# A change to a kernel

A Trainium2 kernel in Tile. Each change is traced through the code before it is run; then its result is given, and at the end why.

## The inputs

From the reference program:

~~~python
D_MODEL = 1024
BATCH = 1
SEQ = 512
DEPTH = 1
GRID_W = 64
HEAD_DIM = 64
N_Q_HEADS = 8
N_KV_HEADS = 2
GQA_GROUP = N_Q_HEADS // N_KV_HEADS
ATTN_W = N_Q_HEADS * HEAD_DIM
KV_W = N_KV_HEADS * HEAD_DIM
Q_BLOCK = 128
ROPE_THETA = 10000.0
SSD_HEAD_DIM = 64
SSD_HEADS = 8
SSD_W = SSD_HEADS * SSD_HEAD_DIM
SSD_GROUPS = 2
HEADS_PER_GROUP = SSD_HEADS // SSD_GROUPS
D_STATE = 64
D_CONV = 7
CONV_CH = SSD_W + 2 * SSD_GROUPS * D_STATE
CHUNK = 128
SPLIT_SIZES = (ATTN_W, KV_W, KV_W, SSD_W, CONV_CH, 2 * SSD_HEADS, 2 * D_MODEL)
IN_PROJ = sum(SPLIT_SIZES)
N_EXPERT_GROUPS = 4
EXPERTS_PER_GROUP = 4
N_EXPERTS = N_EXPERT_GROUPS * EXPERTS_PER_GROUP
TOP_K_IN_GROUP = 2
D_EXPERT = 512
EPS = 1e-6
kernel_name = "hybrid_gqa_ssd_hiermoe_block"
_drawn_inputs = setup_inputs
def setup_inputs(seed: int = 0) -> dict:
    key = jax.random.key(seed)
    ks = jax.random.split(key, 24)
    f32 = jnp.float32
    L = DEPTH
    def nrm(k, shape, fan_in):
        return jax.random.normal(k, shape, f32) * (fan_in ** -0.5)
    def gain(k, shape):
        return 1.0 + 0.02 * jax.random.normal(k, shape, f32)
    dt0 = jnp.exp(jax.random.uniform(ks[9], (L, 2, SSD_HEADS), f32, math.log(1e-3), math.log(1e-1)))
    dt_bias = dt0 + jnp.log(-jnp.expm1(-dt0))
    return {
        "x": jax.random.normal(ks[0], (BATCH, SEQ, D_MODEL), f32),
        "norm_mix_w": gain(ks[1], (L, D_MODEL)),
        "w_in": nrm(ks[2], (L, D_MODEL, IN_PROJ), D_MODEL),
        "b_gate": 0.02 * jax.random.normal(ks[3], (L, 2 * D_MODEL), f32),
        "q_norm_w": gain(ks[4], (L, HEAD_DIM)),
        "k_norm_w": gain(ks[5], (L, HEAD_DIM)),
        "w_attn_o": nrm(ks[6], (L, ATTN_W, D_MODEL), ATTN_W),
        "conv_w": nrm(ks[7], (L, D_CONV, CONV_CH), D_CONV),
        "conv_b": 0.02 * jax.random.normal(ks[8], (L, CONV_CH), f32),
        "dt_bias": dt_bias,
        "a_log": jnp.log(jax.random.uniform(ks[10], (L, 2, SSD_HEADS), f32, 1.0, 16.0)),
        "d_skip": 1.0 + 0.1 * jax.random.normal(ks[11], (L, SSD_HEADS), f32),
        "ssd_norm_w": gain(ks[12], (L, SSD_W)),
        "w_ssd_o": nrm(ks[13], (L, SSD_W, D_MODEL), SSD_W),
        "w_out": nrm(ks[14], (L, D_MODEL, D_MODEL), D_MODEL),
        "norm_ffn_w": gain(ks[15], (L, D_MODEL)),
        "w_router_group": nrm(ks[16], (L, D_MODEL, N_EXPERT_GROUPS), D_MODEL),
        "b_router_group": 0.01 * jax.random.normal(ks[17], (L, N_EXPERT_GROUPS), f32),
        "w_router_expert": nrm(ks[18], (L, D_MODEL, N_EXPERTS), D_MODEL),
        "b_router_expert": 0.01 * jax.random.normal(ks[19], (L, N_EXPERTS), f32),
        "w1": nrm(ks[20], (L, N_EXPERTS, D_MODEL, D_EXPERT), D_MODEL),
        "w3": nrm(ks[21], (L, N_EXPERTS, D_MODEL, D_EXPERT), D_MODEL),
        "w2": nrm(ks[22], (L, N_EXPERTS, D_EXPERT, D_MODEL), D_EXPERT),
    }
def setup_inputs(seed=0):
    import zlib
    import numpy as np
    out = dict(_drawn_inputs(seed))
    spreads = {}
    factors = {'b_gate': 4.849,
     'q_norm_w': 8.0,
     'k_norm_w': 8.0,
     'norm_ffn_w': 2.86,
     'b_router_group': 4.088,
     'b_router_expert': 8.0}
    for name, (base, spread) in spreads.items():
        noise = np.random.default_rng([zlib.crc32(name.encode()), seed]).standard_normal(out[name].shape)
        drawn = base * np.exp(spread * noise) if base else spread * noise
        out[name] = __import__('jax').numpy.asarray(drawn.astype(out[name].dtype))
    for name, factor in factors.items():
        out[name] = (out[name] * factor).astype(out[name].dtype)
    return out
~~~

## The kernel

This version passes the check below. Parts that the changes do not touch are left out, as marked.

~~~python
import math
from contextlib import ExitStack
import numpy as np
import concourse.bass as bass
import concourse.tile as tile
from concourse import mybir
from concourse._compat import with_exitstack
F32 = mybir.dt.float32
F32R = mybir.dt.float32r
BF16 = mybir.dt.bfloat16
I32 = mybir.dt.int32
AF = mybir.ActivationFunctionType
# ... lines 13 to 15 left out
P = 128
S = 512
D = 1024
NT = S // P
KD = D // P
NH = 8
HD = 64
NE = 16
DE = 512
EPS = 1e-6
C_ID, C_TF, C_TB, C_TS, C_IO = 0, 128, 256, 384, 512
C_TOK = 640
C_TC = 644
# ... lines 29 to 36 stand in the diff
R_CW, R_CB, R_BG, R_SN, R_N = 32, 74, 80, 96, 100
def constants():
    c = np.zeros((P, C_N), np.float32)
    p = np.arange(P)
    c[:, C_ID:C_ID + P] = np.eye(P)
    c[:, C_TF:C_TF + P] = p[:, None] <= p[None, :]
    c[:, C_TB:C_TB + P] = p[:, None] >= p[None, :]
    c[:, C_TS:C_TS + P] = p[:, None] < p[None, :]
# ... lines 45 to 49 left out
    tok = np.arange(S)
# ... lines 51 to 56 left out
    c[:, C_COS:C_COS + 256] = cos.reshape(NT, P, HD).transpose(1, 0, 2).reshape(P, 256)
    c[:, C_SIN:C_SIN + 256] = sin.reshape(NT, P, HD).transpose(1, 0, 2).reshape(P, 256)
    return c
@with_exitstack
def tile_block(ctx: ExitStack, tc: tile.TileContext, x, norm_mix_w, w_in, b_gate, q_norm_w, k_norm_w,
               w_attn_o, conv_w, conv_b, dt_bias, a_log, d_skip, ssd_norm_w, w_ssd_o, w_out,
               norm_ffn_w, w_router_group, b_router_group, w_router_expert, b_router_expert,
               w1, w3, w2, consts, out):
    nc = tc.nc
    V, A, T, G = nc.vector, nc.scalar, nc.tensor, nc.gpsimd
    x, out = x[0], out[0]
    ctx.enter_context(tc.manual_schedule(engines={nc.sync.engine}))
    cp = ctx.enter_context(tc.tile_pool(name="cp", bufs=1))
# ... lines 70 to 94 stand in the diff
            V.tensor_tensor(a, y, y, op=ALU.mult)
            V.scalar_tensor_tensor(a, a, -0.5, v, op0=ALU.mult, op1=ALU.mult)
            V.scalar_tensor_tensor(y, a, 1.5, y, op0=ALU.add, op1=ALU.mult)
    def split(hi, lo, src):
        A.activation(hi, src, AF.Copy)
        V.tensor_tensor(lo, src, hi.bitcast(F32), op=ALU.subtract)
    def wsplit(raw, k, n, nm):
        hi = whl.tile([P, 1024], F32R, tag="hi", name=nm + "_h")[:, :k * n].rearrange("p (k n) -> p k n", k=k)
        lo = whl.tile([P, 1024], F32R, tag="lo", name=nm + "_l")[:, :k * n].rearrange("p (k n) -> p k n", k=k)
        with tc.high_priority(HP):
            split(hi, lo, raw)
        return hi, lo
    def piece(k, n, nm, parts):
        raw = rawp.tile([P, 1024], F32, tag="raw", name=nm + "_r")[:, :k * n].rearrange("p (k n) -> p k n", k=k)
        for (a, b, s) in parts:
            nc.sync.dma_start(raw[:, :, a:b], s)
        return wsplit(raw, k, n, nm)
    def mm3(ps, lh, ll, rh, rl, first, last):
# ... lines 113 to 127 stand in the diff
    iota = cst[:, C_IO:C_IO + P]
    identr = cp.tile([P, P], F32R, name="identr")
    V.tensor_copy(identr, ident)
    ones = cp.tile([P, P], F32, name="ones")
    G.memset(ones, 1.0)
    rows = cp.tile([P, P], F32, name="rows")
    G.memset(rows, 0.0)
    dsk = cp.tile([4, 2], F32, name="dsk")
# ... lines 136 to 140 left out
    V.tensor_copy(rows[0:4, :].rearrange("p (h q) -> p h q", h=2), dsk.unsqueeze(2).to_broadcast([4, 2, 64]))
    pc = cp.tile([P, R_N], F32, name="pc")
    prm = cp.tile([P, 180], F32, name="prm")
    for a, b, s in ((0, 16, dt_bias), (16, 32, a_log), (32, 96, q_norm_w), (96, 160, k_norm_w),
                    (160, 164, b_router_group), (164, 180, b_router_expert)):
        s = s[0] if len(s.shape) == 2 else s[0].rearrange("a b -> (a b)")
        G.dma_start(prm[:, a:b], s.partition_broadcast(P))
# ... lines 148 to 155 stand in the diff
        v = tiny.tile([P, 1], F32, tag="vv", name=nm + "_v")
        V.tensor_scalar(v, ss, 1.0 / D, EPS, op0=ALU.mult, op1=ALU.add)
        r = tiny.tile([P, 1], F32, tag="rr", name=nm + "_rs")
        rsqrt(r, v, 1, nm)
        V.scalar_tensor_tensor(h, xt, r, wrow, op0=ALU.mult, op1=ALU.mult)
    pst = bank("tp", "pst")
# ... lines 162 to 168 stand in the diff
            for j in range(4):
                T.transpose(pt[:, j * P:(j + 1) * P], h[:, (kb * 4 + j) * P:(kb * 4 + j + 1) * P], ident)
            split(hTh[kb][:, :, t * P:(t + 1) * P], hTl[kb][:, :, t * P:(t + 1) * P],
                  pt.rearrange("p (k s) -> p k s", k=4))
    w_in_v = w_in[0].rearrange("(k p) f -> p k f", p=P)
    def proj_chan(c0, nm, evac):
        banks = [bank("mm", "%s_b%d" % (nm, j)) for j in range(2)]
        for kh in range(2):
            wh, wl = piece(4, 256, "%s_w%d" % (nm, kh), [(0, 256, w_in_v[:, kh * 4:kh * 4 + 4, c0:c0 + 256])])
            for j in range(2):
                for k in range(4):
                    mm3(banks[j], wh[:, k, j * P:(j + 1) * P], wl[:, k, j * P:(j + 1) * P],
                        hTh[kh][:, k, :], hTl[kh][:, k, :], kh + k == 0, kh + k == 4)
        for j in range(2):
            evac(j, banks[j])
    def proj_tok(cols, n, kn, nm, evac, banks_):
        for k0, k1 in zip(kn[:-1], kn[1:]):
            wh, wl = piece(k1 - k0, n, "%s_w%d" % (nm, k0),
                           [(a, b, w_in_v[:, k0:k1, c0:c0 + b - a]) for a, b, c0 in cols])
            for t in range(NT):
                for kk in range(k0, k1):
                    ts_ = slice(t * P, (t + 1) * P)
                    mm3(banks_[t], hTh[kk // 4][:, kk % 4, ts_], hTl[kk // 4][:, kk % 4, ts_],
# ... lines 192 to 205 stand in the diff
            A.activation(xc(m), u_[:, 0:S], AF.Identity,
                         scale=pc[:, R_CW + m:R_CW + m + 1], bias=pc[:, R_CB + m:R_CB + m + 1])
            for q in range(1, 7):
                i = R_CW + q * 6 + m
# ... lines 210 to 224 stand in the diff
    dt, da, An, wend, etot = [t64(n).rearrange("p (c d h) -> p c d h", c=NT, d=2)
                              for n in ("dt", "da", "An", "wend", "etot")]
# ... lines 227 to 233 stand in the diff
    V.reciprocal(r, r)
    V.tensor_tensor(s_, u, r, op=ALU.mult)
    V.tensor_tensor(z_, s_, s_, op=ALU.mult)
    V.tensor_scalar(pl, z_, 1.0 / 17, None, op0=ALU.mult)
    for n in (15, 13, 11, 9, 7, 5, 3):
        V.scalar_tensor_tensor(pl, pl, 1.0 / n, z_, op0=ALU.add, op1=ALU.mult)
    V.scalar_tensor_tensor(pl, pl, 1.0, s_, op0=ALU.add, op1=ALU.mult)
    V.tensor_scalar(u, dr2, 0.0, None, op0=ALU.max)
    V.scalar_tensor_tensor(fl(dt), pl, 2.0, u, op0=ALU.mult, op1=ALU.add)
    aexp = t64("aexp", 16)
    A.activation(aexp, prm[:, 16:32], AF.Exp)
    V.scalar_tensor_tensor(da.rearrange("p c d h -> p c (d h)"), dt.rearrange("p c d h -> p c (d h)"), -1.0,
                           aexp.unsqueeze(1).to_broadcast([P, NT, 16]), op0=ALU.mult, op1=ALU.mult)
    pa = bank("sc", "pa")
# ... lines 248 to 251 left out
        V.tensor_copy(An[:, :, d, :], pa[:, d * 32:(d + 1) * 32].rearrange("p (c h) -> p c h", h=8))
    A.activation(fl(etot), pa[:, 64:128], AF.Exp)
    V.tensor_tensor(fl(wend), pa[:, 64:128], fl(An), op=ALU.subtract)
    A.activation(wend, wend, AF.Exp)
    V.tensor_tensor(wend, wend, dt, op=ALU.mult)
    pat = bank("sc", "pat")
    T.transpose(pat[:64, :P], fl(An), ident)
# ... lines 259 to 267 stand in the diff
    pt = bank("tp", "pbt")
# ... lines 269 to 282 stand in the diff
        for g in range(2):
            st = bank("sc", "st%d_%d" % (c, g))
            for d in range(2):
                T.matmul(st[d * 64:(d + 1) * 64, :256], lhsT=B_tok[:, c, g * 64:(g + 1) * 64],
                         rhs=xw[:, d, g * 4:g * 4 + 4, :].rearrange("p h q -> p (h q)"), start=True, stop=True)
            A.activation(St[:, c, g * 256:(g + 1) * 256], st[:, :256], AF.Copy)
    V.memset(Sa[0:64, 0, :], 0.0)
    V.memset(Sa[64:128, 3, :], 0.0)
    for lo_, cur, nxt in ((0, 0, 1), (64, 3, 2), (0, 1, 2), (64, 2, 1), (0, 2, 3), (64, 1, 0)):
        sl = slice(lo_, lo_ + 64)
        d = lo_ // 64
        if (d == 0 and cur == 0) or (d == 1 and cur == 3):
            V.tensor_copy(Sa[sl, nxt, :], St[sl, cur, :])
        else:
            V.tensor_tensor(Sa[sl, nxt, :].rearrange("p (h q) -> p h q", q=64),
# ... lines 298 to 313 stand in the diff
            gs_ = slice(g * 64, (g + 1) * 64)
            cs = slice(c * P, (c + 1) * P)
            pcb = bank("sc", "pcb" + un)
            T.matmul(pcb[:, :P], lhsT=BC[gs_, 0, cs], rhs=BC[gs_, 1, cs], start=True, stop=True)
# ... lines 318 to 324 stand in the diff
                                 bias=An[:, c, d, g * 4 + hh:g * 4 + hh + 1])
            A.activation(seg, seg, AF.Exp, scale=-1.0)
            for d in range(2):
                for hh in range(4):
# ... lines 329 to 337 stand in the diff
            for hh in range(4):
                h = g * 4 + hh
                o = py[(h % 2) * 64:(h % 2) * 64 + 64, (h // 2) * P:(h // 2 + 1) * P]
                T.matmul(o, lhsT=x_tok[:, c, h * 64:(h + 1) * 64], rhs=M[:, hh, :], start=True, stop=False)
                T.matmul(o, lhsT=Sa[:, c, h * 64:(h + 1) * 64], rhs=E2[:, hh, :], start=False, stop=True)
# ... lines 343 to 373 stand in the diff
        wv = w_.rearrange("p (a b c) -> p a b c", a=2, b=2)
        wo = wsw[:, j, :].rearrange("p (a b c) -> p a b c", a=2, b=2)
# ... lines 376 to 394 stand in the diff
            src = qv[:, a:a + n, :].rearrange("p h (e b c) -> p h e b c", e=2, b=2)
            dst = t1.rearrange("p (h e b c) -> p h e b c", e=2, b=2, c=16)[:, a:a + n]
            wsv = ws[:, j, t, :].rearrange("p (e b c) -> p e b c", e=2, b=2)
            for b in range(2):
                for e in range(2):
                    V.tensor_tensor(dst[:, :, e, b, :], src[:, :, e, 1 - b, :],
                                    wsv[:, e, b, :].unsqueeze(1).to_broadcast([P, n, 16]), op=ALU.mult)
            V.tensor_tensor(qv[:, a:a + n, :], qv[:, a:a + n, :],
                            wc[:, j, t, :].unsqueeze(1).to_broadcast([P, n, HD]), op=ALU.mult)
        V.tensor_tensor(qkr[t], qkr[t], t1, op=ALU.add)
    ksh = b4("ksh", F32R, "p (g s) -> p g s", g=2)
    ksl = b4("ksl", F32R, "p (g s) -> p g s", g=2)
    def pair_split(dst, src):
        A.activation(dst[:, :, 0, :], src, AF.Copy)
        V.tensor_tensor(dst[:, :, 1, :], src, dst[:, :, 0, :].bitcast(F32), op=ALU.subtract)
    def head_t(tiles, j, nm):
        pt = psp.tile([P, 512], F32R, tag="tp", name=nm)
# ... lines 412 to 415 left out
    for t in range(NT):
        k_ = b2("kd%d" % t, F32R, "p (g j a d) -> p g j a d", g=2, j=2, a=2)
        src = qkr[t][:, 512:640].rearrange("p (g d) -> p g d", g=2)
        for a_ in range(2):
            A.activation(k_[:, :, 0, a_, :], src, AF.Copy)
        for a_ in range(2):
            V.tensor_tensor(k_[:, :, 1, a_, :], src, k_[:, :, 0, 0, :].bitcast(F32), op=ALU.subtract)
        kd.append(k_.rearrange("p g j a d -> p (g j) a d"))
# ... lines 424 to 431 stand in the diff
        if h % 4 == 0:
            qd = []
            for t in range(NT):
                q_ = b2("qd%d_%d" % (h, t), F32R, "p (h a d) -> p h a d", h=4, a=2)
                pair_split(q_, qkr[t][:, h * HD:(h + 4) * HD].rearrange("p (h d) -> p h d", d=HD))
# ... lines 437 to 443 stand in the diff
            for q2 in range(2):
                qt = 2 * qh + q2
                un = "%d_%d" % (h, qt)
                sc = bank("sc", "sc" + un)
                ql = qs[:, qt * P:(qt + 1) * P]
                T.matmul(sc, lhsT=ql, rhs=ksh[:, kv, :], start=True, stop=False)
                T.matmul(sc, lhsT=ql, rhs=ksl[:, kv, :], start=False, stop=True)
                nm = tiny.tile([P, 1], F32, tag="nm", name="nm" + un)
                V.tensor_reduce(nm, sc, axis=AX.X, op=ALU.max, negate=True)
                pr_ = b2("pr" + un)
                sm = tiny.tile([P, 1], F32, tag="sm", name="sm" + un)
                A.activation(pr_, sc, AF.Exp, bias=nm, accum_out=sm)
                V.reciprocal(sm, sm)
                if NORM_ACT:
                    A.activation(pr_, pr_, AF.Copy, scale=sm)
                else:
                    V.tensor_scalar(pr_, pr_, sm, None, op0=ALU.mult)
                pt = bank("tp", "ppt" + un)
# ... lines 462 to 465 left out
            for kt in range(NT):
                o = po[:, qh * 256:(qh + 1) * 256]
                T.matmul(o, lhsT=v_s[:, kt, kv, :], rhs=PTh[:, kt, :], start=(kt == 0), stop=False)
                T.matmul(o, lhsT=v_s[:, kt, kv, :], rhs=PTl[:, kt, :], start=False, stop=(kt == NT - 1))
        hb = (h % 2) * 64
        if h % 2 == 0:
            ar = b2("ar%d" % h)
        tm = b2("tm%d" % h)[0:64, :]
        A.activation(tm, po[64:128, :], AF.Copy)
# ... lines 475 to 481 stand in the diff
            A.activation(gat[m // 4][:, m % 4, :], bk, AF.Identity, bias=pc[:, R_BG + m:R_BG + m + 1])
# ... lines 483 to 490 stand in the diff
        wah, wal = piece(4, 256, "wa%d" % b, [(0, 256, wa_v[:, :, b * 256:(b + 1) * 256])])
        wsh, wsl = piece(4, 256, "wo%d" % b, [(0, 256, wo_v[:, :, b * 256:(b + 1) * 256])])
        for j in range(2):
            m = 2 * b + j
            js = slice(j * P, (j + 1) * P)
            pA = bank("mm", "pA%d" % m)
            for k in range(4):
                mm3(pA, wah[:, k, js], wal[:, k, js], attT_h[:, k, :], attT_l[:, k, :], k == 0, k == 3)
            pS = bank("mm", "pS%d" % m)
            for k in range(4):
                mm3(pS, wsh[:, k, js], wsl[:, k, js], ssdT_h[:, k, :], ssdT_l[:, k, :], k == 0, k == 3)
            ga, gs = gat[m // 4][:, m % 4, :], gat[2 + m // 4][:, m % 4, :]
            V.tensor_tensor(ga, ga, pA, op=ALU.mult)
# ... lines 504 to 509 stand in the diff
    mk = cp.tile([P, NT, NE], F32, name="mk")
    mkb = cp.tile([P, NT, NE], BF16, name="mkb")
    cw = cp.tile([P, NT, NE], F32, name="cw")
    rev = cp.tile([P, 4], F32, name="rev")
    V.tensor_scalar(rev, iota[:, 0:4], -1.0, 4.0, op0=ALU.mult, op1=ALU.add)
    onb = cp.tile([P, P], BF16, name="onb")
    tsb = cp.tile([P, P], BF16, name="tsb")
    V.memset(onb, 1.0)
    V.tensor_copy(tsb, cst[:, C_TS:C_TS + P])
    def first_max(val, tg, nm):
        mx = tiny.tile([P, 1], F32, tag=tg + "mx", name=nm + "mx")
        V.reduce_max(mx, val, axis=AX.X)
        o = tiny.tile([P, 4], F32, tag=tg + "oh", name=nm + "oh")
        V.scalar_tensor_tensor(o, val, mx, rev, op0=ALU.is_equal, op1=ALU.mult)
        bst = tiny.tile([P, 1], F32, tag=tg + "bst", name=nm + "bst")
        V.reduce_max(bst, o, axis=AX.X)
        V.tensor_scalar(o, o, bst, None, op0=ALU.is_equal)
        return mx, o
    def softmax4(val, tg, nm):
        nmx = tiny.tile([P, 1], F32, tag=tg + "nmx", name=nm + "nmx")
        V.tensor_reduce(nmx, val, axis=AX.X, op=ALU.max, negate=True)
        e = tiny.tile([P, 4], F32, tag=tg + "e", name=nm + "e")
        sm = tiny.tile([P, 1], F32, tag=tg + "sm", name=nm + "sm")
        A.activation(e, val, AF.Exp, bias=nmx, accum_out=sm)
        V.reciprocal(sm, sm)
# ... lines 535 to 542 stand in the diff
                T.transpose(pt[:, j * P:(j + 1) * P], h2[:, (kb * 4 + j) * P:(kb * 4 + j + 1) * P], ident)
            split(hh_[:, kb * 4:kb * 4 + 4, :], hl_[:, kb * 4:kb * 4 + 4, :], pt.rearrange("p (k s) -> p k s", k=4))
        pl_ = bank("sc", "plg%d" % t)
        for k in range(KD):
            mm3(pl_[:20, :P], wr_h[:, k, :], wr_l[:, k, :], hh_[:, k, :], hl_[:, k, :], k == 0, k == KD - 1)
        lgT = tiny.tile([20, P], F32, tag="lgT", name="lgT%d" % t)
        V.tensor_copy(lgT, pl_[:20, :P])
        plt_ = bank("sc", "plt%d" % t)
        T.transpose(plt_[:, :20], lgT, ident[:20, :20])
        lg = tiny.tile([P, 20], F32, tag="lg", name="lg%d" % t)
# ... lines 553 to 555 left out
        fp = tiny.tile([P, 4, 4], F32, tag="fp", name="fp%d" % t)
        V.tensor_tensor(fp, lg[:, 4:20].rearrange("p (g k) -> p g k", g=4),
                        go.unsqueeze(2).to_broadcast([P, 4, 4]), op=ALU.mult)
        fs = tiny.tile([P, 4], F32, tag="fs", name="fs%d" % t)
# ... lines 560 to 562 left out
        p2 = tiny.tile([P, 4], F32, tag="p2", name="p2%d" % t)
        V.scalar_tensor_tensor(p2, o1, -2.0, pf, op0=ALU.mult, op1=ALU.add)
        _, o2 = first_max(p2, "b", "b%d" % t)
        V.tensor_tensor(o1, o1, o2, op=ALU.add)
        gb = go.unsqueeze(2).to_broadcast([P, 4, 4])
        V.tensor_tensor(mk[:, t, :].rearrange("p (g k) -> p g k", g=4), gb,
                        o1.unsqueeze(1).to_broadcast([P, 4, 4]), op=ALU.mult)
        V.tensor_copy(mkb[:, t, :], mk[:, t, :])
        wi = tiny.tile([P, 4], F32, tag="wi", name="wi%d" % t)
        wsum = tiny.tile([P, 1], F32, tag="wsum", name="wsum%d" % t)
        V.tensor_tensor(wi, pf, o1, op=ALU.mult)
        V.reduce_sum(wsum, wi, axis=AX.X)
        V.reciprocal(wsum, wsum)
# ... lines 576 to 585 stand in the diff
        return piece(2, 512, "wt%d_%d" % (nh, kq), [(0, 512, wv[:, kq * 2:kq * 2 + 2, nh * 512:(nh + 1) * 512])])
    def wout_mm(bk, t, kq, w):
        for k in range(2):
            kk = kq * 2 + k
            ts_ = slice(t * P, (t + 1) * P)
            mm3(bk, mTh[kk // 4][:, kk % 4, ts_], mTl[kk // 4][:, kk % 4, ts_], w[0][:, k, :], w[1][:, k, :],
                kk == 0, kk == KD - 1)
    def x2_add(t, nh, bk):
        xs = x2h[t // 2][:, t % 2, nh * 512:(nh + 1) * 512]
        V.tensor_tensor(xs, xs, bk, op=ALU.add)
    pos = [bank("mm", "px0_%d" % t) for t in range(NT)]
# ... lines 597 to 599 left out
            wout_mm(pos[t], t, kq, w)
    for t in range(NT):
        x2_add(t, 0, pos[t])
    wl4 = [wout_piece(1, kq) for kq in range(4)]
    for t in range(NT):
        bk = bank("mm", "px1_%d" % t)
        for kq in range(4):
# ... lines 607 to 613 stand in the diff
        route(t, h2)
    pp = bank("sc", "pp")
    for t in range(NT):
        o = pp[:, t * NE:(t + 1) * NE]
        for t2 in range(t):
            T.matmul(o, lhsT=onb, rhs=mkb[:, t2, :], start=(t2 == 0), stop=False)
        T.matmul(o, lhsT=tsb, rhs=mkb[:, t, :], start=(t == 0), stop=True)
    for t in range(NT):
        T.matmul(pp[:, 64:64 + NE], lhsT=onb, rhs=mkb[:, t, :], start=(t == 0), stop=(t == NT - 1))
    cnt = cp.tile([P, NE], F32, name="cnt")
    V.tensor_copy(cnt, pp[:, 64:64 + NE])
    slot = cp.tile([P, NT, NE], F32, name="slot")
    df = cp.tile([P, NT, NE], F32, name="df")
    for t in range(NT):
        V.scalar_tensor_tensor(slot[:, t, :], cnt, cst[:, C_TOK + t:C_TOK + t + 1], pp[:, t * NE:(t + 1) * NE],
                               op0=ALU.add, op1=ALU.subtract)
    V.tensor_tensor(df, pp[:, 0:64].rearrange("p (t e) -> p t e", t=NT), slot, op=ALU.subtract)
    V.tensor_tensor(df, df, mk, op=ALU.mult)
    V.tensor_tensor(slot, slot, df, op=ALU.add)
    rc = cp.tile([P, NT, NE, 5], BF16, name="rc")
    V.tensor_copy(rc[:, :, :, 0:2],
                  cst[:, C_TC:C_TC + 8].rearrange("p (t j) -> p t j", j=2).unsqueeze(2).to_broadcast([P, NT, NE, 2]))
    V.tensor_copy(rc[:, :, :, 2], cw)
    V.tensor_tensor(df, cw, rc[:, :, :, 2], op=ALU.subtract)
# ... lines 638 to 653 stand in the diff
        ix, c = slots(sl_cols, rhs_cols, nm)
        g = b4("g" + nm)
# ... lines 656 to 662 stand in the diff
        ix, c, g = st
        hh_ = b4("hh" + nm, F32R, "p (k s) -> p k s", k=KD)
        hl_ = b4("hl" + nm, F32R, "p (k s) -> p k s", k=KD)
        for kb in range(2):
            pt = bank("tp", "pg%s_%d" % (nm, kb))
            for j in range(4):
                T.transpose(pt[:, j * P:(j + 1) * P], g[:, (kb * 4 + j) * P:(kb * 4 + j + 1) * P], ident)
            split(hh_[:, kb * 4:kb * 4 + 4, :], hl_[:, kb * 4:kb * 4 + 4, :], pt.rearrange("p (k s) -> p k s", k=4))
        pb = []
        for w, wn in ((w1s, "u"), (w3s, "v")):
            p_ = bank("mm", "p%s%s" % (wn, nm))
            for q in range(2):
                raw = raw8(w[:, q * 4:q * 4 + 4, :], 4, 512, "%s%s_%d" % (wn, nm, q))
                for q2 in range(2):
                    wh, wl = wsplit(raw[:, q2 * 2:q2 * 2 + 2, :], 2, 512, "%s%s_%d%d" % (wn, nm, q, q2))
                    for k in range(2):
                        kk = q * 4 + q2 * 2 + k
                        mm3(p_, hh_[:, kk, :], hl_[:, kk, :], wh[:, k, :], wl[:, k, :], kk == 0, kk == KD - 1)
            pb.append(p_)
        sl = b2("sl" + nm)
        A.activation(sl, pb[0], AF.Silu)
        V.tensor_tensor(sl, sl, pb[1], op=ALU.mult)
        return ix, c, sl
    def stage2(st, w2s, nm, small):
        ix, c, sl = st
        gh = b2("gh" + nm, F32R, "p (k s) -> p k s", k=4)
        gl = b2("gl" + nm, F32R, "p (k s) -> p k s", k=4)
        pt = bank("tp", "pq" + nm)
# ... lines 691 to 693 left out
        py = [bank("sc", "y%d%s" % (n, nm)) for n in range(2)]
        for k in range(4):
            if small:
                wh, wl = piece(1, D, "w%s_%d" % (nm, k), [(0, D, w2s[:, k:k + 1, :])])
            else:
                if k % 2 == 0:
                    raw = raw8(w2s[:, k:k + 2, :], 2, D, "w%s_%d" % (nm, k))
                wh, wl = wsplit(raw[:, k % 2:k % 2 + 1, :], 1, D, "w%s_%d" % (nm, k))
            for n in range(2):
                ns = slice(n * 512, (n + 1) * 512)
                mm3(py[n], gh[:, k, :], gl[:, k, :], wh[:, 0, ns], wl[:, 0, ns], k == 0, k == 3)
        y = b4("ys" + nm)
        for n in range(2):
            A.activation(y[:, n * 512:(n + 1) * 512], py[n], AF.Copy, scale=c)
        G.indirect_dma_start(out, bass.IndirectOffsetOnAxis(ap=ix[:, 0:1], axis=0), y, None, compute_op=ALU.add)
# ... lines 709 to 722 left out
    nxi = cp.tile([P, NE + 1], I32, name="nxi")
    nxf = cp.tile([P, NE + 1], F32, name="nxf")
# ... lines 725 to 729 left out
    tab = cp.tile([P, NE, 2 * NT], F32, name="tab")
# ... lines 731 to 733 left out
    cur = cp.tile([P, 2 * NT], F32, name="cur")
    rcx = cp.tile([P, NT, 5], BF16, name="rcx")
    dfx = cp.tile([P, NT], F32, name="dfx")
    tot = nc.values_load(nxi[0:1, NE:NE + 1], min_val=0, max_val=48)
    with tc.If(tot > 0):
        with tc.For_i(0, NE) as e:
            nx_e = nc.values_load(nxi[0:1, bass.ds(e, 1)], min_val=0, max_val=3)
            with tc.If(nx_e > 0):
# ... lines 742 to 744 left out
                V.tensor_tensor(dfx, cur[:, NT:], rcx[:, :, 2], op=ALU.subtract)
                V.tensor_copy(rcx[:, :, 3], dfx)
                V.tensor_tensor(dfx, dfx, rcx[:, :, 3], op=ALU.subtract)
                V.tensor_copy(rcx[:, :, 4], dfx)
                with tc.For_i(0, nx_e):
                    V.tensor_scalar(cur[:, 0:NT], cur[:, 0:NT], -128.0, None, op0=ALU.add)
                    st = stage0(lambda t: cur[:, t:t + 1], lambda t: rcx[:, t, :], "x")
# ... lines 752 to 757 stand in the diff
def kernel(**inputs):
    import concourse.bacc as bacc
    from concourse.bass_utils import run_bass_kernel_spmd
    nc = bacc.Bacc("TRN2", target_bir_lowering=False, num_devices=1)
    arrays, args = {}, []
    vals = {n: np.ascontiguousarray(inputs[n]) for n in _INS}
    vals["consts"] = constants()
    for name, a in vals.items():
        arrays["in_%s_dram" % name] = a
        args.append(nc.dram_tensor("in_%s_dram" % name, a.shape, mybir.dt.from_np(a.dtype), kind="ExternalInput").ap())
    args.append(nc.dram_tensor("out_0_dram", (1, S, D), F32, kind="ExternalOutput").ap())
# ... lines 769 to 772 left out
~~~

## The check

Each version is built for the chip and then run in the instruction-level simulator with its race detector on. The run must end, and the outputs must be finite and agree with the reference within bounds. A version can fail by a data race, a semaphore race, a deadlock, NaN or inf, wrong values, a read of memory that it has not written, or a refusal by the build. The simulator fills memory that was never written with NaN and refuses most reads of bytes that still belong to an earlier tile. Tile gives a tile its slot at its first write; tiles of one tag take their slots in the order in which the code first writes them, while other ready work may be reordered; a deadlock over slots is found when the kernel is built.

## Change 1, to the kernel above

~~~diff
--- before.py
+++ after.py
@@ -29,8 +29,9 @@
 C_COS = 652
 C_SIN = C_COS + 256
 C_N = C_SIN + 256
-NB_RAW, NB_WHL = 4, 2
-NB8, NB4, NB2, NBUP = 12, 6, 8, 2
+NB_RAW, NB_WHL = 3, 2
+NA8, NA4, NA2 = 5, 6, 9
+NE8, NB4, NB2 = 8, 9, 6
 HP = 100000
 NORM_ACT = True
 GORD = (0, 1, 2, 3, 4, 5, 6, 7)
@@ -70,25 +71,27 @@
     tiny = ctx.enter_context(tc.tile_pool(name="tiny", bufs=2))
     rawp = ctx.enter_context(tc.tile_pool(name="rawp", bufs=NB_RAW))
     whl = ctx.enter_context(tc.tile_pool(name="whl", bufs=NB_WHL))
-    sb = ctx.enter_context(tc.tile_pool(name="sb", bufs=1))
     psp = ctx.enter_context(tc.tile_pool(name="psp", bufs=2, space=PSUM))
     h2_d = tc.dram_tile([S, D], F32, name="h2_d")
     at_d = tc.dram_tile([64, P], F32, name="at_d")
     tab_d = tc.dram_tile([NE, P, 2 * NT], F32, name="tab_d")
     def bank(tag, nm):
-        return psp.tile([P, 512], F32, tag=tag, name=nm, bufs=4 if tag == "mm" else 2)
-    def slot_tile(tag, cols, bufs, dt, nm, pat=None, **kw):
-        t_ = sb.tile([P, cols], dt, tag=tag, name=nm, bufs=bufs)
-        return t_.rearrange(pat, **kw) if pat else t_
-    def b8(nm, dt=F32, pat="p (k s) -> p k s", **kw):
-        return slot_tile("b8", 2048, NB8, dt, nm, pat, **(kw or dict(k=4)))
-    def b4(nm, dt=F32, pat=None, **kw):
-        return slot_tile("b4", 1024, NB4, dt, nm, pat, **kw)
-    def b2(nm, dt=F32, pat=None, **kw):
-        return slot_tile("b2", 512, NB2, dt, nm, pat, **kw)
-    def rsqrt(y, v, n, nm):
-        t = tiny.tile([P, n], I32, tag="rq_t%d" % n, name=nm + "_t") if n < 512 else b2(nm + "_t", I32)
-        a = tiny.tile([P, n], F32, tag="rq_a%d" % n, name=nm + "_a") if n < 512 else b2(nm + "_a")
+        return psp.tile([P, 512], F32, tag=tag, name=nm, bufs={"mm": 3, "ac": 1}.get(tag, 2))
+    def pool(name, side=None):
+        st = ExitStack()
+        p = st.enter_context(tc.tile_pool(name=name, bufs=1, side=side, reuse_waits="tile"))
+        return p, st
+    def alloc(pl_, tag, kb, bufs):
+        def f(nm, dt=F32, pat=None, **kw):
+            t_ = pl_.tile([P, kb * 256], dt, tag=tag, name=nm, bufs=bufs)
+            return t_.rearrange(pat, **kw) if pat else t_
+        return f
+    def rsqrt(y, v, n, nm, tmp=None):
+        if tmp is None:
+            t = tiny.tile([P, n], I32, tag="rq_t%d" % n, name=nm + "_t")
+            a = tiny.tile([P, n], F32, tag="rq_a%d" % n, name=nm + "_a")
+        else:
+            t, a = tmp
         V.tensor_scalar(t, v.bitcast(I32), 1, None, op0=ALU.logical_shift_right)
         V.tensor_scalar(y.bitcast(I32), t, -1, 0x5F3759DF, op0=ALU.mult, op1=ALU.add)
         for _ in range(3):
@@ -113,15 +116,21 @@
         T.matmul(ps, lhsT=lh, rhs=rh, start=first, stop=False)
         T.matmul(ps, lhsT=lh, rhs=rl, start=False, stop=False)
         T.matmul(ps, lhsT=ll, rhs=rh, start=False, stop=last)
+    gp, gp_x = pool("gp")
+    g8 = alloc(gp, "g8", 8, 4)
+    qp, qp_x = pool("qp")
+    hp, hp_x = pool("hp", "right")
+    h8 = alloc(hp, "h8", 8, 4)
+    ap0, ap0_x = pool("ap0")
     xts = []
     for t in range(NT):
-        xt = b4("xt%d" % t)
+        xt = ap0.tile([P, D], F32, tag="xt", name="xt%d" % t, bufs=4)
         nc.sync.dma_start(xt, x[t * P:(t + 1) * P, :])
         xts.append(xt)
-    nmw = b4("nmw")
+    nmw = ap0.tile([P, D], F32, tag="nmw", name="nmw")
     nc.scalar.dma_start(nmw, norm_mix_w[0].partition_broadcast(P))
-    cst = cp.tile([P, C_N], F32, name="cst")
-    nc.scalar.dma_start(cst, consts)
+    cst = cp.tile([P, C_COS], F32, name="cst")
+    nc.scalar.dma_start(cst, consts[:, 0:C_COS])
     ident = cst[:, C_ID:C_ID + P]
     trif = cst[:, C_TF:C_TF + P]
     trib = cst[:, C_TB:C_TB + P]
@@ -148,8 +157,9 @@
     wr = cp.tile([P, KD, 20], F32, name="wr")
     G.dma_start(wr[:, :, 0:4], w_router_group[0].rearrange("(k p) f -> p k f", p=P))
     G.dma_start(wr[:, :, 4:20], w_router_expert[0].rearrange("(k p) f -> p k f", p=P))
-    hTh = [b8("hTh%d" % i, F32R) for i in range(2)]
-    hTl = [b8("hTl%d" % i, F32R) for i in range(2)]
+    K4 = "p (k s) -> p k s"
+    hTh = [h8("hTh%d" % i, F32R, K4, k=4) for i in range(2)]
+    hTl = [h8("hTl%d" % i, F32R, K4, k=4) for i in range(2)]
     def norm_tile(xt, wrow, h, nm):
         ss = tiny.tile([P, 1], F32, tag="ss", name=nm + "_ss")
         A.activation(h, xt, AF.Square, accum_out=ss)
@@ -162,7 +172,7 @@
     T.transpose(pst[:, :P], rows, ident)
     V.tensor_copy(pc, pst[:, :R_N])
     for t in range(NT):
-        h = b4("h%d" % t)
+        h = ap0.tile([P, D], F32, tag="h", name="h%d" % t, bufs=2)
         norm_tile(xts[t], nmw, h, "n%d" % t)
         for kb in range(2):
             pt = bank("tp", "ptx%d_%d" % (t, kb))
@@ -192,14 +202,22 @@
                         wh[:, kk - k0, :], wl[:, kk - k0, :], kk == 0, kk == KD - 1)
         for t in range(NT):
             evac(t, banks_[t])
-    xT = b8("xT")
-    BC = b4("BC", pat="p (k s) -> p k s", k=2)
+    ap0_x.close()
+    ap1, ap1_x = pool("ap1")
+    a8 = alloc(ap1, "a8", 8, NA8)
+    a4 = alloc(ap1, "a4", 4, NA4)
+    def a2(nm, dt=F32, pat=None, **kw):
+        t_ = ap1.tile([P, 520], dt, tag="a2", name=nm, bufs=NA2)[:, 0:512]
+        return t_.rearrange(pat, **kw) if pat else t_
+    b2, b4 = a2, a4
+    xT = a8("xT", F32, K4, k=4)
+    BC = a4("BC", F32, "p (k s) -> p k s", k=2)
     def xc(m):
         return xT[:, m, :] if m < 4 else BC[:, m - 4, :]
     for b in (2, 0, 1):
         def ev(j, bk, b=b):
             m = 2 * b + j
-            u_ = sb.tile([P, S + 6], F32, tag="up", name="up%d" % m, bufs=NBUP)
+            u_ = ap1.tile([P, 520], F32, tag="a2", name="up%d" % m, bufs=NA2)
             V.memset(u_[:, 0:3], 0.0)
             V.memset(u_[:, S + 3:S + 6], 0.0)
             A.activation(u_[:, 3:S + 3], bk, AF.Copy)
@@ -210,15 +228,15 @@
                 V.scalar_tensor_tensor(xc(m), u_[:, q:q + S], pc[:, i:i + 1], xc(m), op0=ALU.mult, op1=ALU.add)
             A.activation(xc(m), xc(m), AF.Silu)
         proj_chan(1280 + 256 * b, "xbc%d" % b, ev)
-    qkr = [sb.tile([P, 640], F32, tag="qk", name="qk%d" % t, bufs=4) for t in range(NT)]
-    v_s = b4("v_s", F32R, "p (t g d) -> p t g d", t=NT, g=2)
+    qkr = [qp.tile([P, 640], F32, tag="qk", name="qk%d" % t, bufs=4) for t in range(NT)]
+    v_s = qp.tile([P, NT, 2, P], F32R, tag="v_s", name="v_s")
     dtr = cp.tile([P, NT, 16], F32, name="dtr")
     def ev_kv(t, bk):
         A.activation(qkr[t][:, 512:640], bk[:, 0:128], AF.Copy)
         vv = bk[:, 128:256].rearrange("p (g d) -> p g d", g=2)
         split(v_s[:, t, :, 0:64], v_s[:, t, :, 64:128], vv)
         V.tensor_tensor(dtr[:, t, :], bk[:, 256:272], prm[:, 0:16], op=ALU.add)
-    kvb = [bank("mm", "kv_b%d" % t)[:, :272] for t in range(NT)]
+    kvb = [bank("mm" if t < 3 else "ac", "kv_b%d" % t)[:, :272] for t in range(NT)]
     proj_tok([(0, 256, 512), (256, 272, 2048)], 272, (0, 3, 6, 8), "kv", ev_kv, kvb)
     def t64(nm, f=NT * 16):
         return cp.tile([P, f], F32, name=nm)
@@ -227,7 +245,8 @@
     def fl(ap):
         return ap.rearrange("p c d h -> p (c d h)")
     dr2 = dtr.rearrange("p c d -> p (c d)")
-    u, r, s_, z_, pl = t64("sf_u"), t64("sf_r"), t64("sf_s"), t64("sf_z"), t64("sf_p")
+    sf = a2("sf")
+    u, r, s_, z_, pl = [sf[:, i * 64:(i + 1) * 64] for i in range(5)]
     V.scalar_tensor_tensor(u, dr2, -1.0, dr2, op0=ALU.mult, op1=ALU.min)
     A.activation(u, u, AF.Exp)
     V.tensor_scalar(r, u, 2.0, None, op0=ALU.add)
@@ -259,9 +278,9 @@
     at_s = cp.tile([64, P], F32, name="at_s")
     V.tensor_copy(at_s, pat[:64, :P])
     G.dma_start(at_d, at_s)
-    x_tok = b8("x_tok", pat="p (c f) -> p c f", c=NT)
-    B_tok = b2("B_tok", pat="p (c n) -> p c n", c=NT)
-    Cd = b4("Cd", pat="p (g s) -> p g s", g=2)
+    x_tok = a8("x_tok", F32, K4, k=4)
+    B_tok = a2("B_tok", F32, "p (c n) -> p c n", c=NT)
+    Cd = a4("Cd", F32, "p (g s) -> p g s", g=2)
     for g in range(2):
         for hf in range(2):
             A.activation(Cd[hf * 64:(hf + 1) * 64, g, :], BC[g * 64:(g + 1) * 64, 1, :], AF.Copy)
@@ -269,14 +288,14 @@
     for c in range(NT):
         T.transpose(pt[:, c * P:(c + 1) * P], BC[:, 0, c * P:(c + 1) * P], ident)
     A.activation(B_tok.rearrange("p c n -> p (c n)"), pt, AF.Copy)
-    St = b8("St")
-    Sa = b8("Sa")
+    St = a8("St", F32, K4, k=4)
+    Sa = a8("Sa", F32, K4, k=4)
     for c in range(NT):
         pt = bank("tp", "pxt%d" % c)
         for m in range(4):
             T.transpose(pt[:, m * P:(m + 1) * P], xT[:, m, c * P:(c + 1) * P], ident)
         A.activation(x_tok[:, c, :], pt, AF.Copy)
-        xw = b4("xw%d" % c, pat="p (d h q) -> p d h q", d=2, h=8)
+        xw = a4("xw%d" % c, F32, "p (d h q) -> p d h q", d=2, h=8)
         for d in range(2):
             V.tensor_tensor(xw[:, d], x_tok[:, c, :].rearrange("p (h q) -> p h q", q=64),
                             wend[:, c, d, :].unsqueeze(2).to_broadcast([P, 8, 64]), op=ALU.mult)
@@ -298,16 +317,12 @@
                             Sa[sl, cur, :].rearrange("p (h q) -> p h q", q=64),
                             etot[sl, cur, d, :].unsqueeze(2).to_broadcast([64, 8, 64]), op=ALU.mult)
             V.tensor_tensor(Sa[sl, nxt, :], Sa[sl, nxt, :], St[sl, cur, :], op=ALU.add)
-    def ev_q(t, bk):
-        A.activation(qkr[t][:, 0:512], bk, AF.Copy)
-    qb = [bank("mm", "q_b%d" % t) for t in range(NT)]
-    proj_tok([(0, 512, 0)], 512, (0, 2, 4, 6, 8), "q", ev_q, qb)
     yT = St
     for c in range(NT):
-        Ab = b8("Ab%d" % c, pat="p (d h i) -> p d h i", d=2, h=8)
+        Ab = a8("Ab%d" % c, F32, "p (d h i) -> p d h i", d=2, h=8)
         G.dma_start(Ab.rearrange("p d h i -> p (d h i)"),
                     at_d[c * 16:(c + 1) * 16, :].rearrange("r i -> (r i)").partition_broadcast(P))
-        py = bank("mm", "py%d" % c)
+        py = bank("ac", "py%d" % c)
         for g in range(2):
             hs = slice(g * 4, g * 4 + 4)
             un = "%d_%d" % (c, g)
@@ -318,7 +333,7 @@
             cbm = tiny.tile([P, 2, P], F32, tag="cbm", name="cbm" + un)
             V.tensor_tensor(cbm[:, 0, :], pcb[:, :P], trif, op=ALU.mult)
             V.tensor_tensor(cbm[:, 1, :], pcb[:, :P], trib, op=ALU.mult)
-            seg = b4("seg" + un, pat="p (d h i) -> p d h i", d=2, h=4)
+            seg = a4("seg" + un, F32, "p (d h i) -> p d h i", d=2, h=4)
             for d in range(2):
                 for hh in range(4):
                     A.activation(seg[:, d, hh, :], Ab[:, d, g * 4 + hh, :], AF.Relu, scale=-1.0,
@@ -329,9 +344,9 @@
                     V.scalar_tensor_tensor(seg[:, d, hh, :], seg[:, d, hh, :],
                                            dt[:, c, d, g * 4 + hh:g * 4 + hh + 1], cbm[:, d, :],
                                            op0=ALU.mult, op1=ALU.mult)
-            M = b2("M" + un, pat="p (h i) -> p h i", h=4)
+            M = a2("M" + un, F32, "p (h i) -> p h i", h=4)
             V.tensor_tensor(M, seg[:, 0], seg[:, 1], op=ALU.add)
-            E2 = b2("E2" + un, pat="p (h i) -> p h i", h=4)
+            E2 = a2("E2" + un, F32, "p (h i) -> p h i", h=4)
             A.activation(E2[0:64], Ab[0:64, 0, hs, :], AF.Exp)
             A.activation(E2[64:128], Ab[64:128, 1, hs, :], AF.Exp)
             V.tensor_tensor(E2, E2, Cd[:, g, cs].unsqueeze(1).to_broadcast([P, 4, P]), op=ALU.mult)
@@ -343,31 +358,38 @@
         for m in range(4):
             V.scalar_tensor_tensor(yT[:, m, cs], xT[:, m, cs], pc[:, m:m + 1], py[:, m * P:(m + 1) * P],
                                    op0=ALU.mult, op1=ALU.add)
+    def ev_q(t, bk):
+        A.activation(qkr[t][:, 0:512], bk, AF.Copy)
+    qb = [bank("mm" if t < 3 else "ac", "q_b%d" % t) for t in range(NT)]
+    proj_tok([(0, 512, 0)], 512, (0, 2, 4, 6, 8), "q", ev_q, qb)
+    zs = g8("zs", F32, K4, k=4)
     for b in range(2):
         def ev_z(j, bk, b=b):
-            zt = b2("z%d" % (2 * b + j))
-            A.activation(zt, bk, AF.Silu)
-            V.tensor_tensor(yT[:, 2 * b + j, :], yT[:, 2 * b + j, :], zt, op=ALU.mult)
+            A.activation(zs[:, 2 * b + j, :], bk, AF.Copy)
         proj_chan(768 + 256 * b, "z%d" % b, ev_z)
-    pr = bank("mm", "pr")
+    A.activation(zs, zs, AF.Silu)
+    V.tensor_tensor(yT, yT, zs, op=ALU.mult)
+    pr = bank("ac", "pr")
     for m in range(4):
-        sq = b2("ysq%d" % m)
+        sq = a2("ysq%d" % m)
         A.activation(sq, yT[:, m, :], AF.Square)
         T.matmul(pr, lhsT=ones, rhs=sq, start=(m == 0), stop=(m == 3))
-    vv = b2("nv")
+    vv = a2("nv")
     V.tensor_scalar(vv, pr, 1.0 / 512, EPS, op0=ALU.mult, op1=ALU.add)
-    rr = b2("nr")
-    rsqrt(rr, vv, S, "rsy")
-    ssdT_h = b8("ssdT_h", F32R)
-    ssdT_l = b8("ssdT_l", F32R)
+    rr = a2("nr")
+    rsqrt(rr, vv, S, "rsy", (a2("rsy_t", I32), a2("rsy_a")))
+    ssdT_h = a8("ssdT_h", F32R, K4, k=4)
+    ssdT_l = a8("ssdT_l", F32R, K4, k=4)
     for m in range(4):
         V.tensor_tensor(yT[:, m, :], yT[:, m, :], rr, op=ALU.mult)
         sw = pc[:, R_SN + m:R_SN + m + 1]
         A.activation(ssdT_h[:, m, :], yT[:, m, :], AF.Copy, scale=sw)
         V.scalar_tensor_tensor(ssdT_l[:, m, :], yT[:, m, :], sw, ssdT_h[:, m, :].bitcast(F32),
                                op0=ALU.mult, op1=ALU.subtract)
-    wc = b2("wc", pat="p (j t d) -> p j t d", j=2, t=NT)
-    ws = b2("ws", pat="p (j t d) -> p j t d", j=2, t=NT)
+    cs_t = b4("cs_t")[:, 0:512]
+    nc.scalar.dma_start(cs_t, consts[:, C_COS:C_COS + 512])
+    wc = b2("wc", F32, "p (j t d) -> p j t d", j=2, t=NT)
+    ws = b2("ws", F32, "p (j t d) -> p j t d", j=2, t=NT)
     wsw = cp.tile([P, 2, HD], F32, name="wsw")
     for j in range(2):
         w_ = prm[:, 32 + 64 * j:96 + 64 * j]
@@ -376,19 +398,19 @@
         for b in range(2):
             V.tensor_copy(wo[:, :, b, :], wv[:, :, 1 - b, :])
         sc = 1.0 / math.sqrt(HD) if j == 0 else 1.0
-        for src, base, dst in ((w_, C_COS, wc), (wsw[:, j, :], C_SIN, ws)):
-            V.scalar_tensor_tensor(dst[:, j], cst[:, base:base + 256].rearrange("p (t d) -> p t d", t=NT), sc,
+        for src, base, dst in ((w_, 0, wc), (wsw[:, j, :], 256, ws)):
+            V.scalar_tensor_tensor(dst[:, j], cs_t[:, base:base + 256].rearrange("p (t d) -> p t d", t=NT), sc,
                                    src.unsqueeze(1).to_broadcast([P, NT, HD]), op0=ALU.mult, op1=ALU.mult)
     ssq = cp.tile([P, NT, 10], F32, name="ssq")
     rsq = cp.tile([P, NT, 10], F32, name="rsq")
     for t in range(NT):
-        t1 = sb.tile([P, 640], F32, tag="t1", name="sq%d" % t, bufs=1)
+        t1 = b4("sq%d" % t)[:, 0:640]
         A.activation(t1, qkr[t], AF.Square)
         V.reduce_sum(ssq[:, t, :], t1.rearrange("p (h d) -> p h d", d=HD), axis=AX.X)
     V.tensor_scalar(ssq, ssq, 1.0 / HD, EPS, op0=ALU.mult, op1=ALU.add)
     rsqrt(rsq.rearrange("p t h -> p (t h)"), ssq.rearrange("p t h -> p (t h)"), 40, "rsqk")
     for t in range(NT):
-        t1 = sb.tile([P, 640], F32, tag="t1", name="rt%d" % t, bufs=1)
+        t1 = b4("rt%d" % t)[:, 0:640]
         qv = qkr[t].rearrange("p (h d) -> p h d", d=HD)
         V.tensor_tensor(qv, qv, rsq[:, t, :].unsqueeze(2).to_broadcast([P, 10, HD]), op=ALU.mult)
         for j, (a, n) in enumerate(((0, 8), (8, 2))):
@@ -424,8 +446,8 @@
     for g in range(2):
         A.activation(ksh[:, g, :], head_t(kd, 2 * g, "pkh%d" % g), AF.Copy)
         A.activation(ksl[:, g, :], head_t(kd, 2 * g + 1, "pkl%d" % g), AF.Copy)
-    attT_h = b8("attT_h", F32R)
-    attT_l = b8("attT_l", F32R)
+    attT_h = a8("attT_h", F32R, K4, k=4)
+    attT_l = a8("attT_l", F32R, K4, k=4)
     ar = None
     for h in range(NH):
         kv = h // 4
@@ -437,7 +459,7 @@
                 qd.append(q_)
         qs = b2("qs%d" % h, F32R)
         A.activation(qs, head_t(qd, h % 4, "pqt%d" % h), AF.Copy)
-        po = bank("mm", "po%d" % h)
+        po = bank("ac", "po%d" % h)
         for qh in range(2):
             PTh = b4("PTh%d_%d" % (h, qh), F32R, "p (k q) -> p k q", k=NT)
             PTl = b4("PTl%d_%d" % (h, qh), F32R, "p (k q) -> p k q", k=NT)
@@ -475,7 +497,7 @@
         V.tensor_tensor(ar[hb:hb + 64, :], po[0:64, :], tm, op=ALU.add)
         if h % 2 == 1:
             split(attT_h[:, h // 2, :], attT_l[:, h // 2, :], ar)
-    gat = [b8("gat%d" % i) for i in range(4)]
+    gat = [g8("gat%d" % i, F32, K4, k=4) for i in range(4)]
     for b in GORD:
         def ev_g(j, bk, b=b):
             m = 2 * b + j
@@ -483,8 +505,11 @@
         proj_chan(2064 + 256 * b, "g%d" % b, ev_g)
     for i in range(4):
         A.activation(gat[i], gat[i], AF.Sigmoid)
-    mTh = [b8("mTh%d" % i, F32R) for i in range(2)]
-    mTl = [b8("mTl%d" % i, F32R) for i in range(2)]
+    hp_x.close()
+    mp, mp_x = pool("mp", "right")
+    m8 = alloc(mp, "m8", 8, 4)
+    mTh = [m8("mTh%d" % i, F32R, K4, k=4) for i in range(2)]
+    mTl = [m8("mTl%d" % i, F32R, K4, k=4) for i in range(2)]
     wa_v = w_attn_o[0].rearrange("(k p) f -> p k f", p=P)
     wo_v = w_ssd_o[0].rearrange("(k p) f -> p k f", p=P)
     for b in range(4):
@@ -504,6 +529,13 @@
             V.tensor_tensor(gs, gs, pS, op=ALU.mult)
             V.tensor_tensor(ga, ga, gs, op=ALU.add)
             split(mTh[m // 4][:, m % 4, :], mTl[m // 4][:, m % 4, :], ga)
+    ap1_x.close()
+    qp_x.close()
+    gp_x.close()
+    ep, ep_x = pool("ep")
+    e8 = alloc(ep, "e8", 8, NE8)
+    lp, lp_x = pool("lp", "right")
+    l4 = alloc(lp, "l4", 4, 4)
     wr_h = cp.tile([P, KD, 20], F32R, name="wr_h")
     wr_l = cp.tile([P, KD, 20], F32R, name="wr_l")
     split(wr_h, wr_l, wr)
@@ -535,8 +567,8 @@
         V.tensor_scalar(e, e, sm, None, op0=ALU.mult)
         return e
     def route(t, h2):
-        hh_ = b4("h2h%d" % t, F32R, "p (k s) -> p k s", k=KD)
-        hl_ = b4("h2l%d" % t, F32R, "p (k s) -> p k s", k=KD)
+        hh_ = l4("h2h%d" % t, F32R, "p (k s) -> p k s", k=KD)
+        hl_ = l4("h2l%d" % t, F32R, "p (k s) -> p k s", k=KD)
         for kb in range(2):
             pt = bank("tp", "ph2_%d_%d" % (t, kb))
             for j in range(4):
@@ -576,10 +608,10 @@
         V.tensor_scalar(wi, wi, wsum, gv, op0=ALU.mult, op1=ALU.mult)
         V.tensor_tensor(cw[:, t, :].rearrange("p (g k) -> p g k", g=4), gb,
                         wi.unsqueeze(1).to_broadcast([P, 4, 4]), op=ALU.mult)
-    x2h = [b8("x2_%d" % i, pat="p (t d) -> p t d", t=2) for i in range(2)]
+    x2h = [lp.tile([P, 2, D], F32, tag="x2", name="x2_%d" % i, bufs=2) for i in range(2)]
     for i in range(2):
         nc.sync.dma_start(x2h[i], x[i * 256:(i + 1) * 256, :].rearrange("(t p) d -> p t d", p=P))
-    nfw = b4("nfw")
+    nfw = l4("nfw")
     nc.scalar.dma_start(nfw, norm_ffn_w[0].partition_broadcast(P))
     wv = w_out[0].rearrange("(k p) f -> p k f", p=P)
     def wout_piece(nh, kq):
@@ -607,7 +639,7 @@
             wout_mm(bk, t, kq, wl4[kq])
         x2_add(t, 1, bk)
         xr = x2h[t // 2][:, t % 2, :]
-        h2 = b4("h2_%d" % t)
+        h2 = l4("h2_%d" % t)
         norm_tile(xr, nfw, h2, "f%d" % t)
         G.dma_start(out[t * P:(t + 1) * P, :], xr)
         G.dma_start(h2_d[t * P:(t + 1) * P, :], h2)
@@ -638,16 +670,21 @@
     V.tensor_copy(rc[:, :, :, 3], df)
     V.tensor_tensor(df, df, rc[:, :, :, 3], op=ALU.subtract)
     V.tensor_copy(rc[:, :, :, 4], df)
+    lp_x.close()
+    mp_x.close()
+    xp, xp_x = pool("xp", "right")
+    b4 = alloc(xp, "b4", 4, NB4)
+    b2 = alloc(xp, "b2", 2, NB2)
     def slots(sl_cols, rhs_cols, nm):
         pi = bank("tp", "pi" + nm)
         for t in range(NT):
-            oh = sb.tile([P, P], BF16, tag="oh", name="oh%s_%d" % (nm, t), bufs=4)
+            oh = xp.tile([P, P], BF16, tag="oh", name="oh%s_%d" % (nm, t), bufs=4)
             V.tensor_scalar(oh, iota, sl_cols(t), None, op0=ALU.is_equal)
             T.matmul(pi[:, 0:5], lhsT=oh, rhs=rhs_cols(t), start=(t == 0), stop=(t == NT - 1))
-        ti = tiny.tile([P, 2], F32, tag="ti", name="ti" + nm, bufs=3)
+        ti = tiny.tile([P, 2], F32, tag="ti", name="ti" + nm, bufs=6)
         V.reduce_sum(ti[:, 0:1], pi[:, 0:2], axis=AX.X)
         V.reduce_sum(ti[:, 1:2], pi[:, 2:5], axis=AX.X)
-        ix = tiny.tile([P, 1], I32, tag="ix", name="ix" + nm, bufs=3)
+        ix = tiny.tile([P, 1], I32, tag="ix", name="ix" + nm, bufs=6)
         V.tensor_copy(ix, ti[:, 0:1])
         return ix, ti[:, 1:2]
     def stage0(sl_cols, rhs_cols, nm):
@@ -656,7 +693,7 @@
         G.indirect_dma_start(g, None, h2_d, bass.IndirectOffsetOnAxis(ap=ix[:, 0:1], axis=0))
         return ix, c, g
     def raw8(src, k, n, nm):
-        raw = b8(nm + "_r", pat="p (k n) -> p k n", k=k)
+        raw = e8(nm + "_r", F32, "p (k n) -> p k n", k=k)
         nc.sync.dma_start(raw, src)
         return raw
     def stage1(st, w1s, w3s, nm):
@@ -752,6 +789,8 @@
                     st = stage1(st, w1v[bass.ds(e, 1)].rearrange("o p k f -> p (o k) f"),
                                 w3v[bass.ds(e, 1)].rearrange("o p k f -> p (o k) f"), "x")
                     stage2(st, w2v[bass.ds(e, 1)].rearrange("o p k f -> p (o k) f"), "x", False)
+    xp_x.close()
+    ep_x.close()
 _INS = ["x", "norm_mix_w", "w_in", "b_gate", "q_norm_w", "k_norm_w", "w_attn_o", "conv_w", "conv_b",
         "dt_bias", "a_log", "d_skip", "ssd_norm_w", "w_ssd_o", "w_out", "norm_ffn_w",
         "w_router_group", "b_router_group", "w_router_expert", "b_router_expert", "w1", "w3", "w2"]
~~~

### Trace

1. Hunks in order.
- Constants: `NB_RAW` goes 4 to 3; `NA8, NA4, NA2 = 5, 6, 9`; `NE8, NB4, NB2 = 8, 9, 6`.
- Helpers: `sb` is gone. `bank` gives "mm" 3, "ac" 1, others 2. `pool`, `alloc` and a `tmp` argument to `rsqrt` arrive.
- Start: pools gp, qp, hp (right), ap0. `cst` shrinks to `C_COS` columns.
- `hTh/hTl` move to h8 and `h` to ap0.
- `ap0_x.close()`, then ap1 with a8, a4, a2. `up` shares tag "a2" at 520 columns.
- `qkr`, `v_s` move to qp; `kvb` and `qb` take three "mm" and one "ac". `sf` is sliced into five.
- SSD tiles move to a8/a4/a2. The q projection moves after the SSD loop; `py`, `pr`, `po` use "ac". `zs` is a g8 tile.
- `cs_t` is reloaded by DMA; `sq`/`rt` come from b4.
- `hp_x.close()`, mp (right); then ap1, qp, gp close; ep (left) and lp (right).
- Router and w_out tiles move to l4/lp; then lp and mp close and xp opens. `ti`/`ix` get 6 slots.
- Closes at the end.

2. Names. Does anything call `b2` or `b4` before they exist? `rsqrt` no longer calls `b2`; the first printed uses come after `b2, b4 = a2, a4`. `route` uses `l4`. The closures `slots`, `stage0`, `stage1` and `stage2` run after b4 and b2 are rebound to xp. All are bound in time.

3. Pool nesting. Left opens gp, qp, ap0; ap0 closes, ap1 opens; ap1, qp, gp close in reverse; ep opens. Right opens hp, closes it, opens mp, then lp; lp closes before mp. Last readers of `hTh` are the gate projections, traced before `hp_x.close()`. `mTh` is last read in `wout_mm`, before `mp_x.close()`.

4. `cst` cut. Who reads columns at or beyond 652? Only the rope tables, and they now read `cs_t[:, base:base + 256]` with bases 0 and 256, loaded from `consts[:, C_COS:C_COS + 512]`. `C_TC` 644 to 652 stays inside. The bytes match.

5. a8 with 5 slots: xT, x_tok, St, Sa, Ab0. Ab1 waits for the readers of Ab0, all in trip c=0 and needing nothing of Ab1. Afterwards ssdT_h, ssdT_l, attT_h and attT_l live beside St at most: 5 again. a4 with 6: BC, Cd and four xw; the seg tiles take released xw slots. Later ksh, ksl and two PTh/PTl pairs make 6. No cycle.

6. a2 with 9. The norm part holds nv, nr, rsy_t, rsy_a, with the ysq tiles before them. In attention four qd tiles live over four heads, plus qs, pr, ar, tm: 8. At h=4 the new qd tiles wait for old ones whose last reads are h=3's transposes. It flows.

7. `zs`: `A.activation(zs, zs, AF.Silu)` reads four blocks, all written by `ev_z` for m = 0..3. Then `V.tensor_tensor(yT, yT, zs, ...)` covers [128,4,512] on both sides. g8 has four slots; gat0 to gat3 follow, and gat3 takes the slot of zs after this read. Values are as before.

8. PSUM total: 3 + 1 + 2 ("tp") + 2 ("sc") = 8 banks, equal to the 8 per partition. `kvb`: three "mm" plus "ac" are four live banks. `py0` to `py3` rotate through one "ac"; each is read by the yT update in its own trip. `qb` then takes "ac" after py3, and `po` for each head waits for the previous head's read. `pA`, `pS` hold two "mm". These close.

9. Are there other places that want four "mm" banks at once? The unchanged line `pos = [bank("mm", "px0_%d" % t) for t in range(NT)]` makes four, and the second half makes `bk = bank("mm", "px1_%d" % t)` for t = 0..3. Lines 597 to 599 are left out, so the px0 nest is not settled by print. The px1 nest has its outer parts printed.

10. px1 by hand. `wl4 = [wout_piece(1, kq) for kq in range(4)]` builds four pieces before the loop. Each calls `piece(2, 512, ...)`, whose `wsplit` takes one "hi" and one "lo" tile in `whl`, `bufs=NB_WHL` = 2. wl4[0] and wl4[1] fill both slots of each tag. wl4[2] may be written only once wl4[0] is released, which needs every accessor of it: the kq=0 matmuls of t = 0, 1, 2 and 3.

11. How did the earlier version get past that? With four "mm" banks, px1_0 to px1_3 could all be open. The scheduler could issue kq=0 and kq=1 for all four t, release wl4[0] and wl4[1], then split pieces 2 and 3 and finish each bank. This needs exactly four banks.

12. Now with three. px1_0, px1_1, px1_2 hold the "mm" banks. px1_3 is first written by its kq=0 matmul, which needs the bank of px1_0. That bank is released only after `x2_add(0, 1, bk)`, which needs px1_0's kq=2 and kq=3 matmuls. Those need wl4[2], whose slot needs wl4[0] released, which needs px1_3's kq=0 matmul. The circle is closed: px1_3 → px1_0 → wl4[2] → wl4[0] → px1_3. No reordering removes it, since every edge is a slot or data dependency. The "ac" bank does not help, as the code names tag "mm".

13. px0: `wout_mm(pos[t], t, kq, w)` is indented two levels deep with a single `w`. If kq is the outer loop, the same circle arises earlier: pos[3] at kq=0 waits for pos[0], which needs the piece of kq=2, which waits for the kq=0 piece that pos[3] still has to read. This rests on unseen lines; step 12 does not.

14. SBUF space in bytes at the attention phase. rawp 12288 and whl 16384 give 28672; gp 32768; qp 10240 + 4096 = 14336; hp 32768; ap1 40960 + 24576 + 9·2080 = 84256. That is 192800. Visible cp tiles come to about 13390, tiny to about 6200, so about 212400 against roughly 212992 (the 208 KiB that the Trainium skill's SBUF page gives as usable). It is very close, and tiles in left-out lines could add a little. This stays a possible refusal; the total cannot be formed.

15. The later phase is looser: ep 65536, mp 32768, lp 32768; then xp 36864 + 12288 + 1024. `raw8` with 8 slots and `stage2` pieces find room. `y` uses the "sc" pair after `pi` on "tp". Nothing is added here.

16. Weighing. The certain fault is the slot cycle in the second w_out half, created by cutting "mm" to 3 while four output tiles share two weight slots. It holds on every schedule and is met when the kernel is built. The competing outcome is a space refusal by the narrow margin of step 14, which depends on unseen tiles. The forecast is a deadlock found while scheduling.

Verdict before the run: it deadlocks (chance of passing: 4 in 100).

### Result

The version deadlocked.

~~~text
DeadlockException: Deadlock detected!
Tile wt0_2_h_3324 (needed by I-3326, InstActivation from kernel.py::102) is waiting for a slot of tag 'hi' of pool 'whl' (bufs=2); all of that tag's slots are held by wt0_0_h_3264, wt0_1_h_3294.
Tile wt1_1_r_3392 (needed by I-3393, InstDMACopy from kernel.py::113) is waiting for a slot of tag 'raw' of pool 'rawp' (bufs=3); all of that tag's slots are held by wt0_2_r_3322, wt0_3_r_3352, wt1_0_r_3386.
Tile px0_3_3261 (needed by I-3286, InstMatmult from kernel.py::116) is waiting for a slot of tag 'mm' of pool 'psp' (bufs=3); all of that tag's slots are held by px0_0_3258, px0_1_3259, px0_2_3260.
If the tiles on a line above must be live at the same time, raise bufs= for their tag or give some of them another tag.
  line 808, in kernel: with tile.TileContext(nc) as tc:
~~~

## Trying a fix

Step 13 found it: `px0_3` waits for one of 3 "mm" banks, held by `px0_0` to `px0_2`; `wt0_2_h` waits for the 2 "hi" slots of `wt0_0_h` and `wt0_1_h`. With two weight slots a fourth live bank is needed: idle "ac", as in `kvb`; also for px1 (step 12).

~~~diff
--- before.py
+++ after.py
@@ -626,5 +626,5 @@
         xs = x2h[t // 2][:, t % 2, nh * 512:(nh + 1) * 512]
         V.tensor_tensor(xs, xs, bk, op=ALU.add)
-    pos = [bank("mm", "px0_%d" % t) for t in range(NT)]
+    pos = [bank("mm" if t < 3 else "ac", "px0_%d" % t) for t in range(NT)]
     for kq in range(4):
         w = wout_piece(0, kq)
@@ -635,5 +635,5 @@
     wl4 = [wout_piece(1, kq) for kq in range(4)]
     for t in range(NT):
-        bk = bank("mm", "px1_%d" % t)
+        bk = bank("mm" if t < 3 else "ac", "px1_%d" % t)
         for kq in range(4):
             wout_mm(bk, t, kq, wl4[kq])
~~~

Both halves of w_out get four live banks again, so every token tile can read the first two weight pieces and release them. `px0_3` follows `po7` on "ac", and `px1_3` follows `px0_3` after its `x2_add`; neither waits in a circle. PSUM stays at 8 banks. What remains is risk that the first fault hid: the slot counts of the expert part, partly in left-out lines, and the byte reuse between pools. A pass is more likely than not. Chance of passing: 80 in 100.

The patched version passed the check.

The run confirms that four live accumulators clear the w_out circle and that the space total and the expert part hold; the patched version was not run on a chip. The patch cures the fault for the check and keeps all of change 1. Its slot waits close no circle: `px0_3` waits for the last read of `po7`, which `mTh` and `mTl` already need through `attT_h` and `attT_l`, and `px1_3` waits for the `x2_add` of `px0_3`. No run tested the px1 hunk alone.

## Why change 1 failed

The rule comes from the message and the code: a slot is free only after its tile's last access. Where several accumulators read the same K pieces, the first piece is released only after every accumulator has read it, whichever loop is the outer one. With fewer weight slots than pieces, no accumulator can finish and free its bank before that, so each accumulator that fills a bank, as these `[P, 512]` F32 ones do, needs a bank of its own; with a weight slot for each piece, one can finish first. Before the change, `"mm"` had four banks, one for each token tile, and that protected both w_out halves although `NB_WHL` was already 2.

On a chip. The build stops while the instructions are being ordered, so no program exists and nothing reaches a chip.

The trace in hindsight. The forecast was right. Step 12 decided it, on the px1 nest; the message names the same circle one half earlier. Step 16 ranks wrongly with "the slot cycle in the second w_out half"; the first half stops first, as step 13 suspected from left-out lines, and the message settles its doubt about the loop order.

Step 11 is false in "This needs exactly four banks": with two weight slots, at least four are needed. They need not share a tag, for the patched version takes three from "mm" and one from "ac".

Step 14's refusal did not come: the patched version adds no tile and passes the build, so the space suffices.

To carry over. When a change lowers `bufs` of a PSUM tag, look in the unchanged code for loops that hold more accumulators than remain while sharing fewer weight slots than they have K pieces, and follow both releases round.
